# A change to a kernel

A Trainium2 kernel in Tile. Each change is traced through the code before it is run; then its result is given, and at the end why.

## The inputs

From the reference program:

~~~python
D_MODEL = 1024
BATCH = 1
SEQ = 512
DEPTH = 2
GRID_W = 64
CTX_LEN = 256
N_MIXERS = 2
N_ATTN_LAYERS = (DEPTH + N_MIXERS - 1) // N_MIXERS
N_RET_LAYERS = DEPTH // N_MIXERS
HEAD_DIM = 64
N_HEADS = D_MODEL // HEAD_DIM
N_KV_HEADS = N_HEADS // 4
GQA_GROUP = N_HEADS // N_KV_HEADS
WINDOW = 128
ATTN_BLOCK = 128
ATTN_PROJ = (N_HEADS + 2 * N_KV_HEADS) * HEAD_DIM
RET_HEADS = D_MODEL // 256
RET_QK_DIM = D_MODEL // RET_HEADS
RET_V_DIM = 2 * D_MODEL // RET_HEADS
RET_VWIDTH = 2 * D_MODEL
RET_CHUNK = 128
RET_PROJ = 2 * D_MODEL + 2 * RET_VWIDTH
D_FF = -(-8 * D_MODEL // (3 * 256)) * 256
ROPE_BASE = 10000.0
EPS = 1e-6
NEG_INF = -1e30
kernel_name = 'hybrid_swa_sink_retention_dit'
_drawn_inputs = setup_inputs
def setup_inputs(seed: int = 0) -> dict:
    key = jax.random.key(seed)
    ks = jax.random.split(key, 19)
    f32 = jnp.float32
    def nrm(k, shape, scale):
        return jax.random.normal(k, shape, f32) * scale
    gamma = 1.0 - 2.0 ** (-5.0 - np.arange(RET_HEADS))
    decay_init = jnp.asarray(np.log(gamma / (1.0 - gamma)), dtype=f32)
    return {
        'x': nrm(ks[0], (BATCH, SEQ, D_MODEL), 1.0),
        'c': nrm(ks[1], (BATCH, D_MODEL), 1.0),
        'ctx': nrm(ks[2], (BATCH, CTX_LEN, D_MODEL), 1.0),
        'c_ctx': nrm(ks[3], (D_MODEL,), 1.0),
        'ada_w': nrm(ks[4], (DEPTH, D_MODEL, 6 * D_MODEL), 0.5 * D_MODEL ** -0.5),
        'ada_b': nrm(ks[5], (DEPTH, 6 * D_MODEL), 0.02),
        'norm1_g': 1.0 + nrm(ks[6], (DEPTH, D_MODEL), 0.02),
        'norm2_g': 1.0 + nrm(ks[7], (DEPTH, D_MODEL), 0.02),
        'ffn_w_in': nrm(ks[8], (DEPTH, D_MODEL, 2 * D_FF), D_MODEL ** -0.5),
        'ffn_w_out': nrm(ks[9], (DEPTH, D_FF, D_MODEL), D_FF ** -0.5),
        'attn_w_qkv': nrm(ks[10], (N_ATTN_LAYERS, D_MODEL, ATTN_PROJ), D_MODEL ** -0.5),
        'attn_q_norm': 1.0 + nrm(ks[11], (N_ATTN_LAYERS, HEAD_DIM), 0.02),
        'attn_k_norm': 1.0 + nrm(ks[12], (N_ATTN_LAYERS, HEAD_DIM), 0.02),
        'attn_sink': nrm(ks[13], (N_ATTN_LAYERS, N_HEADS), 0.5),
        'attn_w_o': nrm(ks[14], (N_ATTN_LAYERS, N_HEADS * HEAD_DIM, D_MODEL), (N_HEADS * HEAD_DIM) ** -0.5),
        'ret_w_qkvg': nrm(ks[15], (N_RET_LAYERS, D_MODEL, RET_PROJ), D_MODEL ** -0.5),
        'ret_decay_logit': decay_init[None, None, :] + nrm(ks[16], (N_RET_LAYERS, 2, RET_HEADS), 0.01),
        'ret_gn_g': 1.0 + nrm(ks[17], (N_RET_LAYERS, RET_VWIDTH), 0.02),
        'ret_w_o': nrm(ks[18], (N_RET_LAYERS, RET_VWIDTH, D_MODEL), RET_VWIDTH ** -0.5),
    }
def setup_inputs(seed=0):
    import zlib
    import numpy as np
    out = dict(_drawn_inputs(seed))
    spreads = {}
    factors = {'norm1_g': 7.681,
     'norm2_g': 6.412,
     'attn_q_norm': 8.0,
     'attn_k_norm': 8.0,
     'attn_sink': 8.0,
     'ret_gn_g': 8.0}
    for name, (base, spread) in spreads.items():
        noise = np.random.default_rng([zlib.crc32(name.encode()), seed]).standard_normal(out[name].shape)
        drawn = base * np.exp(spread * noise) if base else spread * noise
        out[name] = jnp.asarray(drawn.astype(out[name].dtype))
    for name, factor in factors.items():
        out[name] = (out[name] * factor).astype(out[name].dtype)
    return out
~~~

## The kernel

This version passes the check below. Parts that the changes do not touch are left out, as marked.

~~~python
import math
from contextlib import ExitStack
import concourse.bass as bass
import concourse.tile as tile
from concourse import mybir
from concourse._compat import with_exitstack
F32 = mybir.dt.float32
F32R = mybir.dt.float32r
BF16 = mybir.dt.bfloat16
AF = mybir.ActivationFunctionType
ALU = mybir.AluOpType
P = 128
D = 1024
KT = D // P
SX = 512
SC = 256
HD = 64
NH = 16
NKV = 4
DFF = 2816
FT = DFF // P
FFN_GROUPS = (2, 4, 4, 4, 4, 4)
RH = 4
# ... lines 24 to 31 stand in the diff
C_QG = C_G + 32
C_KG = C_QG + 1
C_SINK = C_KG + 1
C_DEC = C_SINK + 16
C_GN = C_DEC + 8
C_EPS = C_GN + 16
C_C = C_EPS + 1
N_SMALL = C_C + 16
NM = 7
# ... lines 41 to 43 left out
def dit_kernel(ctx, tc, xT, cT, crow, small, consts, masks, tabs0, tabs1, jtab, adaQ, adaN, adaT, wst, out):
    nc = tc.nc
    mult, add, sub = ALU.mult, ALU.add, ALU.subtract
# ... lines 47 to 50 left out
    cp = ctx.enter_context(tc.tile_pool(name="cp", bufs=1, reuse_waits="tile"))
    rp = ctx.enter_context(tc.tile_pool(name="rp", bufs=1, reuse_waits="tile"))
    psJ = ctx.enter_context(tc.tile_pool(name="psJ", bufs=1, reuse_waits="tile", space=PSUM))
    def T(pool, cols, tag, bufs, dt=F32):
        return pool.tile([P, cols], dt, tag=tag, bufs=bufs, name=tag)
    def pj(n=512):
        return T(psJ, 512, "pj", 2)[:, :n]
    sm_t = cp.tile([P, N_SMALL], F32, name="small_sb")
    cst = cp.tile([P, 256], F32, name="const_sb")
    nc.sync.dma_start(sm_t, small)
    ident, bd = cst[:, 0:128], cst[:, 128:256]
    ones = cp.tile([P, P], F32, name="ones_sb")
    nc.gpsimd.memset(ones, 1.0)
    eps = sm_t[:, C_EPS:C_EPS + 1]
    mods = {(l, s): cp.tile([P, 6, 8], F32, name=f"mod{l}{s}") for l in range(2) for s in range(2)}
# ... lines 66 to 68 left out
    nc.vector.tensor_scalar(gm2, sm_t[:, C_G:C_G + 32], -2.0, None, op0=mult)
    qk_gain = cp.tile([P, 2], F32, name="qk_gain")
    nc.vector.tensor_scalar(qk_gain[:, 0:1], sm_t[:, C_QG:C_QG + 1], -0.25, None, op0=mult)
    nc.vector.tensor_scalar(qk_gain[:, 1:2], sm_t[:, C_KG:C_KG + 1], -2.0, None, op0=mult)
    nsink = cp.tile([P, NH], F32, name="nsink")
    nc.vector.tensor_scalar(nsink, sm_t[:, C_SINK:C_SINK + NH], -1.0, None, op0=mult)
    order = mybir.DependencyInfo(mybir.DependencyClass.NoSync, mybir.DependencyReason.DATA)
    turn = {"pre": None, "lnexp": [], "silu": []}
    def after(ins, others):
        for o in others:
            tc.add_manual_dep(ins.ins, o.ins.name, order, reason="table set turn")
    def ln_exp_turn():
        pre = nc.scalar.preload_act_table_set("natural_log_exp_and_others")
        after(pre, turn["silu"])
        turn.update(pre=pre, lnexp=[], silu=[])
    def lnexp(*args, **kw):
        ins = nc.scalar.activation(*args, **kw)
        after(ins, [turn["pre"]])
        turn["lnexp"].append(ins)
        return ins
    def silu(out_, in_):
        ins = nc.scalar.activation(out_, in_, AF.Silu)
        after(ins, turn["silu"][:1] or turn["lnexp"])
        turn["silu"].append(ins)
    def fold_gain(l, s, which, d0=0, d1=8):
        g0 = (2 * l + which) * 8
        nc.vector.scalar_tensor_tensor(acol[l, s, which][:, d0:d1], mods[l, s][:, 3 * which + 1, d0:d1], 1.0,
# ... lines 96 to 110 left out
    def next_w(pool, own=2, raw=None):
        raw = raw or w_raw()
        hi, lo = w_parts(pool, own)
        nc.scalar.copy(hi, raw)
        nc.vector.tensor_tensor(lo, raw, hi, op=sub)
        return hi, lo
    def mm3(o, w, x, first, last):
# ... lines 118 to 121 left out
        return nc.tensor.matmul(o, whi, xlo, start=False, stop=last)
# ... lines 123 to 125 left out
    def project_pair(ws, hs, os, between=None, at=2):
        for k in range(KT):
            for w, o in zip(ws, os):
                ins = mm3(o, (w[0][:, k * P:(k + 1) * P], w[1][:, k * P:(k + 1) * P]), hs[k], k == 0, k == KT - 1)
            if k == at and between:
                between([ins])
    def split(t, hi, lo):
        nc.scalar.copy(hi, t)
        return nc.vector.tensor_tensor(lo, t, hi, op=sub)
    def load_stream(s):
        res = []
        if s == 0:
            for k in range(KT):
                t = T(rp, 512, "res", 12)
                nc.sync.dma_start(t, xT[:, k, :])
                res.append(t)
        else:
            for k in range(0, KT, 2):
                t = T(rp, 512, "res", 12)
                nc.sync.dma_start(t.rearrange("p (a n) -> p a n", a=2), cT[:, k:k + 2, :])
                res += [t[:, 0:SC], t[:, SC:2 * SC]]
        return res
    def t_sq(n):
        return T(rp, 512, "sq", 2)[:, :n]
# ... lines 150 to 160 left out
    def add_square(s, k, t, c=slice(None), eng=nc.vector, tmp=t_sq, fresh=True):
# ... lines 162 to 166 left out
        ins = nc.scalar.activation(sq, t[:, c], AF.Square)
        eng.tensor_tensor(ssq[s][:, c], ssq[s][:, c], sq, op=add)
        return ins
    def rms(s, c=slice(None), bank=pj, behind=()):
        y = ssq[s][:, c]
        n = y.shape[1]
        tot = bank()[:, :n]
        after(nc.tensor.matmul(tot, ones, y, start=True, stop=True), behind)
        neg_half_rstd(y, t_sq(n), tot, D)
# ... lines 176 to 185 left out
    def modulate(l, s, which, k, res, h, c=slice(None), t=None, behind=()):
# ... lines 187 to 189 left out
        after(nc.vector.scalar_tensor_tensor(t, res[k][:, c], acol[l, s, which][:, k:k + 1], y, mult, mult), behind)
        hi, lo = h[0][:, c], h[1][:, c]
        b = mods[l, s][:, 3 * which, k:k + 1]
        nc.scalar.activation(hi, t, AF.Identity, bias=b)
        return nc.vector.scalar_tensor_tensor(lo, t, b, hi, add, sub)
    def norm_mod(l, s, which, res):
        h = []
        for k in range(KT):
            h.append(h_tiles(s))
            last = modulate(l, s, which, k, res, h[k])
        return h, last
    def gated_add(s, l, part, d, o, res):
        return nc.vector.scalar_tensor_tensor(res[d], o, mods[l, s][:, part, d:d + 1], res[d], mult, add)
    def cond_rows(pool):
        cr = T(pool, 2048, "crow", 1)
        nc.sync.dma_start(cr, crow.broadcast_to([P, 2048]))
        for i in range(2):
            silu(cr[:, i * 1024:(i + 1) * 1024], cr[:, i * 1024:(i + 1) * 1024])
        return cr
    def ada_tile(l, part, d, streams, cr, behind, room, w=None):
        j = part * 8 + d
        if w is None:
            w = T(room, 1024, "adaw", 1 if l else 3)
        (nc.gpsimd if l else nc.sync).dma_start(w, adaT[l, j])
        for s in streams:
            junk = T(rp, 1024, "y0", 1, BF16) if l else T(room, 1024, "junk", 1, BF16)
            after(nc.vector.tensor_tensor_reduce(junk, w, cr[:, s * 1024:(s + 1) * 1024], 1.0,
                                                 sm_t[:, C_ADAB + l * 48 + j:C_ADAB + l * 48 + j + 1], mult, add,
                                                 mods[l, s][:, part, d:d + 1]), behind)
    A = ExitStack()
    psA = A.enter_context(tc.tile_pool(name="psA", bufs=1, reuse_waits="tile", space=PSUM))
    hpool[0] = A.enter_context(tc.tile_pool(name="hA", bufs=1, reuse_waits="tile", side="right"))
    pT = lambda: T(psA, 512, "pT", 2)
    pO = lambda: T(psA, 512, "pO", 1)
    nc.sync.dma_start(cst, consts)
    def cond_columns(pool):
        t = T(pool, 256, "ccol", 1).rearrange("p (k c) -> p k c", c=32)
        nc.vector.memset(t, 0.0)
        silu(t[:, :, 0:2], sm_t[:, C_C:C_C + 16].rearrange("p (k s) -> p k s", s=2))
        return t
    ccol = cond_columns(hpool[0])
    ln_exp_turn()
    def unit_load(u):
        w = []
        for kk in range(4):
            w.append(T(st_p, 1024, "adan", 8))
            nc.sync.dma_start(w[kk], adaN[u, kk])
        return [t[:, a * 512:(a + 1) * 512] for t in w for a in range(2)]
    def ada_unit(u, w, bank=pT, ccol=ccol):
        part, d0 = u // 2, u % 2 * 4
        o = bank()[:, 0:P]
        for k in range(KT):
            for j in range(4):
                nc.tensor.matmul(o[32 * j:32 * j + 32, :], ccol[:, k, :], w[k][:, j * P:(j + 1) * P],
                                 start=k == 0, stop=k == KT - 1)
        rows = t_sq(P)
        nc.scalar.copy(rows, o)
        def finish():
            t = bank()[:, 0:P]
            nc.tensor.transpose(t, rows, ident)
            tv = t.rearrange("p (j c) -> p c j", c=32)
            for s in range(2):
                nc.vector.tensor_tensor(mods[0, s][:, part, d0:d0 + 4], tv[:, s, :],
                                        sm_t[:, C_ADAB + 4 * u:C_ADAB + 4 * u + 4], op=add)
        return finish
# ... lines 255 to 260 left out
    def ada_quarter(q, w, fill):
        o = pT()[:, 0:256]
        for part in range(2):
            for k2 in range(4):
                for j in range(4):
                    k = 2 * k2 + j // 2
                    c0 = (k % 4) * 256 + j % 2 * P
                    nc.tensor.matmul(o[32 * j:32 * j + 32, part * P:(part + 1) * P], ccol[:, k, :],
                                     w[2 * part + k // 4][:, c0:c0 + P], start=k2 == 0, stop=k2 == 3)
        rows = t_sq(256)
        nc.scalar.copy(rows, o)
        fill()
        t = pT()[:, 0:256]
        for part in range(2):
            nc.tensor.transpose(t[:, part * P:(part + 1) * P], rows[:, part * P:(part + 1) * P], ident)
        tv = t.rearrange("p (f h d c) -> p c h f d", f=2, h=2, d=2)
        bias = sm_t[:, C_ADAB:C_ADAB + 16].rearrange("p (f d) -> p f d", f=2)[:, :, 2 * q:2 * q + 2]
        def columns(s):
            col = mods[0, s][:, 0:2, 2 * q:2 * q + 2]
            nc.vector.tensor_tensor(col, tv[:, s, 0], bias, op=add)
            nc.vector.tensor_tensor(col, tv[:, s, 1], col, op=add)
# ... lines 282 to 296 left out
    def split_w(pool):
        wkv.append((T(pool, 1024, "whi", 2, F32R), T(pool, 1024, "wlo", 2, F32R)))
        nc.scalar.copy(wkv[-1][0], raw[len(wkv) - 1])
    def split_low():
        i = lows.pop(0)
# ... lines 302 to 304 left out
    res0 = [load_stream(0), None]
# ... lines 306 to 310 left out
    res0[1] = load_stream(1)
# ... lines 312 to 317 left out
    for i, mt in enumerate(mtmp):
# ... lines 319 to 323 left out
    kvv = [T(ps_v, 512, "kvv", 3) for _ in range(3)]
    def busy(n):
        nc.tensor.matmul(kvv[2][:, :n], ones, res0[0][0][:, :n], start=True, stop=True)
    def squares0(s):
        for k in range(KT):
            add_square(s, k, res0[s][k], tmp=(t_sq, lambda n: T(st_p, SC, "sc", 2)[:, :n])[s])
    def stats0(s):
        squares0(s)
        rms(s, bank=pT)
    def hidden0(s, *ks, between=()):
        y, ts = ssq[s], []
        for k in ks:
# ... lines 336 to 342 left out
            nc.scalar.activation(h[s][k][0], ts[-1], AF.Identity, bias=mods[0, s][:, 0, k:k + 1])
        for b in between:
            b()
        for k, t in zip(ks, ts):
            nc.vector.scalar_tensor_tensor(h[s][k][1], t, mods[0, s][:, 0, k:k + 1], h[s][k][0], add, sub)
    def keys(s, q):
        for j in range(2):
            o = kvx[j] if s == 0 else kvc[:, j * SC:(j + 1) * SC]
            for i, (a, b) in enumerate(((0, 0), (1, 0), (0, 1))):
                for k in (2 * q, 2 * q + 1):
                    last = nc.tensor.matmul(o, wkv[j][a][:, k * P:(k + 1) * P], h[s][k][b],
                                            start=k + i == 0 and (s == 0 or j == 0),
                                            stop=k == KT - 1 and i == 2, skip_group_check=s == 1)
        return last
    def values(s, q, tiles=None):
        first = None
        for t in tiles or ((0, 1, 2, 3), (4, 5))[s]:
            tok = slice((t - 4 * s) * P, (t - 4 * s) * P + P)
            o = kvv[t // 2][:, t % 2 * 256:t % 2 * 256 + 256]
            for k in (2 * q, 2 * q + 1):
                cs = slice((k % 4) * 256, (k % 4) * 256 + 256)
                (whi, wlo), (hi, lo) = wkv[2 + q // 2], h[s][k]
                for i, (a, b) in enumerate(((hi, whi), (hi, wlo), (lo, whi))):
                    ins = nc.tensor.matmul(o, a[:, tok], b[:, cs], start=k + i == 0 and t % 2 == 0,
                                           stop=k == KT - 1 and i == 2, skip_group_check=True)
                    first = first or ins
        return first
    with tc.manual_schedule(engines={mybir.EngineType.PE, mybir.EngineType.DVE, mybir.EngineType.Activation}):
# ... lines 371 to 378 left out
        keys(0, 0)
# ... lines 380 to 386 left out
        rms(1, bank=pT)
        keys(0, 1)
# ... lines 389 to 395 left out
        c1 = ada_quarter(3, wq[3], lambda: keys(1, 0))
# ... lines 397 to 399 left out
        keys(1, 1)
        hidden0(0, 6, 7)
        c1 = ada_unit(UNITS[0], wu[0])
        keys(0, 2)
# ... lines 404 to 409 left out
        for i, mt in enumerate(mtmp):
            nc.vector.tensor_copy(mask[:, 4 * i * P:4 * i * P + mt.shape[1]], mt)
        c1 = ada_unit(UNITS[2], wu[2])
        keys(1, 2)
        c1()
        keys(0, 3)
        last_key = keys(1, 3)
# ... lines 417 to 422 left out
    kn = [T(ap, 1024, "tt", TTB)[:, :512] for _ in range(3)]
    ksq = [T(ap, 656, "pr", PRB)[:, :512] for _ in range(3)]
    off_grid(ap, 16)
    for a, b, o in zip(kn, ksq, (kvx[0], kvc, kvx[1])):
        nc.scalar.activation(b, o, AF.Square)
        nc.scalar.activation(a, o, AF.Identity, scale=qk_gain[:, 1:2])
    def rope_key(t):
        yy = T(ap, 656, "pr", PRB)[:, :512]
# ... lines 431 to 434 left out
    def key_factor(i):
        tot = pT()
        nc.tensor.matmul(tot, bd, ksq[i], start=True, stop=True)
        y = T(ap, 656, "pr", PRB)[:, :512]
        neg_half_rstd(y, ksq[i], tot, HD)
        nc.vector.tensor_tensor(kn[i], kn[i], y, op=mult)
    def key_parts(e, src, tag="k", bufs=8):
        k1, k2 = T(akv, 512, tag, bufs, F32R), T(akv, 512, tag, bufs, F32R)
        src = src[64 * e:64 * e + 64, :]
        nc.scalar.copy(k1[0:64, :], src)
        nc.scalar.copy(k2[64:128, :], src)
# ... lines 446 to 450 left out
    def make_q(j, raw=None):
        w = next_w(ap, 1, raw)
        qs = T(ap, 48, "qs", 4)[:, 0:36].rearrange("p (f n) -> p f n", f=3)
        sqs, o = [], [None, None]
        def part(s, k0, k1):
# ... lines 456 to 459 left out
        def shape(s):
            n = NTOK[s]
            sq, qn = t_sq(n), t_hn(n)
# ... lines 463 to 476 left out
            nc.scalar.copy(qa[0:64, :], qn[0:64, :])
            nc.scalar.copy(qb[64:128, :], qn[64:128, :])
# ... lines 479 to 482 left out
        def norms():
            tot = pj(12)
            for s, sq in enumerate(sqs):
# ... lines 486 to 492 left out
            for e in range(2):
                hd = 2 * j + e
                nc.vector.tensor_scalar(ue[:, e], ue[:, e], nsink[:, hd:hd + 1], -4.0 / HD, op0=mult, op1=mult)
                stats[hd] = qs
        def first():
            part(0, 0, 5)
        def second():
            part(0, 5, KT)
            shape(0)
            part(1, 0, 3)
        def third():
            part(1, 3, KT)
# ... lines 505 to 507 left out
    q0 = make_q(0, q0_raw)
    with tc.manual_schedule(engines={mybir.EngineType.PE}):
        after(values(0, 2), [last_key])
# ... lines 511 to 529 left out
    for t in range(6):
        v = T(akv, 256, "v", 6)
        nc.scalar.copy(v, kvv[t // 2][:, t % 2 * 256:t % 2 * 256 + 256])
        vt.append(v)
    psS.close()
    psA2 = At.enter_context(tc.tile_pool(name="psA2", bufs=1, reuse_waits="tile", space=PSUM))
    pS = lambda n=512: T(psA2, 512, "S2", 3)[:, :n]
# ... lines 537 to 539 left out
    class Block:
        def __init__(self, g, s, b):
            self.g, self.s, self.b = g, s, b
            self.lk = list(range(max(0, b - 1), min(4, b + 2))) if s == 0 else []
            ck = [4, 5]
            self.keys = ck + self.lk if s == 0 and b == 3 else self.lk + ck
            self.pr, self.tt = [], []
        def score(self, i):
            g, s, b, n = self.g, self.s, self.b, len(self.keys) * P
            hd, nl = 4 * g + i, len(self.lk) * P
            if i % 2 == 0:
                self.st = T(ap, 16, "stat", 4)
            st, c = self.st, 2 * (b + 4 * s)
            qt = q[hd, s][:, b * P:(b + 1) * P]
            pt = T(ap, 656, "pr", PRB)[:, :n + 1]
            top = stats[hd][:, 1, c + hd % 2:c + hd % 2 + 1]
            nc.gpsimd.tensor_copy(pt[:, n:n + 1], top)
            lo, x0 = st[:, i % 2:i % 2 + 1], self.lk[0] * P if nl else 0
            if nl == 384:
                runs = [(nl, SC, 5 * P, [(0, SC, kc)]), (0, nl, 2 * P, [(0, nl, kx)])]
            elif nl == 0:
                runs = [(0, SC, 5 * P, [(0, SC, kc)])]
            elif b == 0:
                runs = [(0, n, 3 * P, [(0, nl, kx), (nl, SC, kc)])]
            else:
                runs = [(0, n, 0, [(0, SC, kc), (SC, nl, kx)])]
            for c0, w, m0, parts in runs:
                bank = pS()[:, :w]
# ... lines 568 to 574 stand in the diff
            if i % 2 == 0:
                return
            y = stats[hd][:, 0, c:c + 2]
            nc.vector.scalar_tensor_tensor(st[:, 2:4], st[:, 0:2], -1.0, y, mult, mult)
            for e in range(2):
                pt = self.pr[i - 1 + e]
                lnexp(pt, pt, AF.Exp, scale=y[:, e:e + 1], bias=st[:, 2 + e:3 + e], accum_out=st[:, 4 + e:5 + e])
            nc.vector.reciprocal(st[:, 6:8], st[:, 4:6])
# ... lines 583 to 602 stand in the diff
            if n % 2 and ki == n - 1:
                return t[:, 0:512].rearrange("p (j e q) -> p e j q", j=2, e=2)[:, e]
            return t.rearrange("p (j k e q) -> p k e j q", j=2, k=2, e=2)[:, ki % 2, e]
        def output(self):
            g, s, b = self.g, self.s, self.b
            O = pO()[:, :256]
            for ki, t in enumerate(self.keys):
                vg = vt[t][:, g * HD:(g + 1) * HD]
                f, l = ki == 0, ki == len(self.keys) - 1
                for e in range(2):
                    ins = nc.tensor.matmul(O[64 * e:64 * e + 64, :], vg, self.moving(ki, e), start=f, stop=l)
                    if f:
                        tc.add_manual_dep(ins.ins, self.last.ins.name, run_dep, reason="value products in one run")
            if g == NKV - 1:
                if b == 0:
                    for e in range(2):
                        o_t[s][2 * g + e] = h_tiles(s)
                for e in range(2):
                    hi, lo = o_t[s][2 * g + e]
                    cs = slice(b * P, b * P + P)
                    split(O[:, e * P:e * P + P], hi[:, cs], lo[:, cs])
                return
            if b % 2 == 0:
# ... lines 626 to 641 stand in the diff
            for bp in range(2):
                cs = slice(bp * 256, bp * 256 + 256)
                split(o_raw[g, 0, bp][:, e * 256:e * 256 + 256], hi[:, cs], lo[:, cs])
            o_t[0][2 * g + e] = (hi, lo)
            oc = t_h(1)
            split(o_raw[g, 1, 0][:, e * 256:e * 256 + 256], oc[:, 0:SC], oc[:, SC:])
            o_t[1][2 * g + e] = (oc[:, 0:SC], oc[:, SC:])
    for piece in make_q(1):
        piece()
# ... lines 651 to 654 left out
    dec = sm_t[:, C_DEC:C_DEC + 8]
# ... lines 656 to 667 left out
    for k in range(NTERM - 1, 0, -1):
        nc.vector.scalar_tensor_tensor(t3, t3, 1.0 / (2 * k + 1), t2, add, mult)
    nc.vector.scalar_tensor_tensor(t3, t3, 1.0, t1, add, mult)
    nc.vector.tensor_scalar(t1, dec, 0.0, None, op0=ALU.min)
    nc.vector.scalar_tensor_tensor(lg, t3, -2.0, t1, mult, add)
    dcol = cp.tile([P, 4, RH], F32, name="dcol")
    nc.vector.tensor_scalar(dcol[:, 0, :], lg[:, 0:4], 128.0, None, op0=mult)
    nc.vector.tensor_scalar(dcol[:, 1, :], lg[:, 4:8], 640.0, None, op0=mult)
# ... lines 676 to 694 stand in the diff
        raw, hi, lo = w_raw(), [], []
        for c in range(2):
            hi.append(T(akv, 512, "k", 8, F32R))
# ... lines 698 to 705 stand in the diff
        for k in range(k0, k1):
            mm3(begun[s, d], wo[d][k], o_t[s][k], k == 0, k == KT - 1)
        if k1 < KT:
            return None
# ... lines 710 to 721 stand in the diff
    At.close()
    AK.close()
    PLAIN, ADA_FROM = 2, 4
    WIDE = SX + SC
    THIRDS = (slice(0, 384), slice(384, WIDE))
# ... lines 727 to 744 stand in the diff
            ws = slice(c0 + k * P, c0 + (k + 1) * P)
            (whi, wlo), (xhi, xlo) = (t[:, ws] for t in b), a(k)
            for i, (p, r) in enumerate(((whi, xhi), (wlo, xhi), (whi, xlo))):
                nc.tensor.matmul(o, p, r, start=first and k + i == 0, stop=k == 3 and i == 2,
                                 skip_group_check=not first)
    def quarter_sums(g, u):
        l_, r_ = slice(0, 512), slice(512, 1024)
        nc.vector.tensor_tensor(g[:, l_], u[:, l_], g[:, l_], op=sub)
# ... lines 753 to 758 left out
    psF = F.enter_context(tc.tile_pool(name="psF", bufs=1, reuse_waits="tile", space=PSUM))
    Q = ExitStack()
    hq = Q.enter_context(tc.tile_pool(name="hq", bufs=1, reuse_waits="tile", side="right"))
    fp = F.enter_context(tc.tile_pool(name="fp", bufs=1, reuse_waits="tile"))
    quarter = lambda: T(hq, 768, "aq", 20, F32R)
    parts = lambda t: (t[:, 0:384], t[:, 384:768])
    bank = lambda n: T(psF, 512, n, 2)[:, 0:384]
    fp32 = [T(ep, 2 * WIDE, "act", 5) for _ in range(4)]
    tm = [fp32[k % 4][:, k // 4 * WIDE:(k // 4 + 1) * WIDE] for k in range(KT)]
    A = {(k, 0): parts(T(ep, 768, "aq", 8, F32R)) for k in range(KT)}
    A.update({(k, 1): parts(quarter()) for k in range(KT)})
    def latent_shape():
        h1 = THIRDS[0]
        for k in range(KT):
            t, b, (hi, lo) = tm[k], mods[0, 0][:, 3, k:k + 1], A[k, 0]
            nc.vector.scalar_tensor_tensor(t[:, 0:SX], xr[k], acol[0, 0, 1][:, k:k + 1], ssq[0], mult, mult)
            nc.scalar.activation(hi, t[:, h1], AF.Identity, bias=b)
            nc.vector.scalar_tensor_tensor(lo, t[:, h1], b, hi, add, sub)
    def context_shape(behind):
        rms(1, behind=behind)
        for k in range(KT):
            for s, c in ((0, slice(0, SX)), (1, slice(SX, WIDE))):
                t = tm[k][:, c]
                if s:
                    nc.vector.scalar_tensor_tensor(t, cres[k], acol[0, 1, 1][:, k:k + 1], ssq[1], mult, mult)
                nc.scalar.activation(t, t, AF.Identity, bias=mods[0, s][:, 3, k:k + 1])
# ... lines 785 to 810 left out
    def project_half(w, i, tag):
        o = bank(tag)
# ... lines 813 to 824 left out
    def first_two(w, w1):
        a, ts = new_act(), []
        for i in range(2):
            X, Y = bank("X"), bank("Y")
            project_pair(w, [A[k, i] for k in range(KT)], (X, Y), None if i else context_shape)
            t = t_sq(384)
# ... lines 831 to 838 left out
    def ada_next(behind):
        if ada_q and f >= ADA_FROM:
            ada_tile(*ada_q.pop(0), cr, [behind], fp)
    def seven():
# ... lines 843 to 856 left out
        if cr:
            ada_next(half)
        X, Y, Z = bank("X"), bank("Y"), bank("Z")
        c11, c12, c22, c21 = t_hn(384), t_hn(384), t_sq(384), t_sq(384)
        a = new_act()
        product(Y, operand["11"], b11, 0, True)
        nc.scalar.copy(c11, Y)
# ... lines 864 to 867 left out
        nc.scalar.copy(c12, Y)
        product(Z, operand[1], t1, 0, True)
        nc.scalar.copy(c21, Z)
        product(Y, operand[3], b3, 0, False)
        nc.scalar.copy(c22, Y)
# ... lines 873 to 879 left out
    streams = ((0, xr, slice(0, SX)), (1, cres, slice(SX, WIDE)))
    def square_and_stats(s, d, t):
        add_square(s, d, t, eng=(nc.vector, nc.gpsimd)[s])
# ... lines 883 to 889 left out
    def output(acts, final):
        gsz = len(acts)
        nd = 1024 // (gsz * P)
        w = []
        def one(s, res, c, d):
            while len(w) * nd <= d:
                w.append(spare_w() if final and len(w) == 2 else next_w(fp, 1, raw_turn()))
            wd = w[d // nd]
            o = bank("Z")[:, 0:SC] if s else pj()
            for k in range(gsz):
                c0 = k * nd * P + (d % nd) * P
                mm3(o, (wd[0][:, c0:c0 + P], wd[1][:, c0:c0 + P]),
                    (acts[k][:, c], acts[k][:, c.start + WIDE:c.stop + WIDE]), k == 0, k == gsz - 1)
            ins = gated_add(s, 0, 5, d, o, res)
            if cr and not final and s == 0 and d % 2:
                ada_next(ins)
            if final:
                square_and_stats(s, d, res[d])
        if final:
            for st in streams:
                for d in range(KT):
                    one(*st, d)
        else:
            for d in range(KT):
                for st in streams:
                    one(*st, d)
    def unit(u):
        w = [T(hq, 768, "aq", 20)[:, 0:512] for _ in range(KT - 4 * (u == 11))]
# ... lines 918 to 920 left out
        for k in range(KT):
            nc.sync.dma_start(w[k], adaN[u, k // 2][:, k % 2 * 512:k % 2 * 512 + 512])
# ... lines 923 to 929 left out
    cr = None
    latent_shape()
    first = first_two([next_w(fp, 1), next_w(fp, 1)], [next_w(fp, 1), spare_w()])
    columns = cond_columns(hq)
    ends = [unit(10), unit(11)]
    token_sums()
    f, prev = 0, None
    for gsz in FFN_GROUPS:
        acts = []
        for i in range(gsz):
            if f < PLAIN:
                acts.append(first[f])
                if f == 1:
                    ends.pop(0)()
            else:
                if f == PLAIN:
                    last_sum()
                a, end = seven()
                acts.append(a)
                if f == PLAIN:
                    ends.pop(0)()
                    cr = cond_rows(fp)
                if i or f == PLAIN + 2:
                    ada_next(end)
            if i == 0 and prev is not None:
                output(prev, False)
            f += 1
        prev = acts
    assert not ada_q
    Q.close()
    H = ExitStack()
    hpool[0] = H.enter_context(tc.tile_pool(name="hR", bufs=1, reuse_waits="tile", side="right"))
    wsel[0] = 0
    output(prev, True)
# ... lines 964 to 971 left out
    qa = R.enter_context(tc.tile_pool(name="qa", bufs=1, reuse_waits="tile"))
    qp = R.enter_context(tc.tile_pool(name="qp", bufs=1, reuse_waits="tile"))
    W4 = lambda n: T(psR, 512, n, 2)
    h_sum = [(T(hS, 512, "sA", 16, F32R), T(hS, 512, "sA", 16, F32R)) for _ in range(KT)]
    h_first = [T(hpool[0], 512, "aq", 12, F32R) for _ in range(4)]
    h_rest = [(T(hpool[0], 512, "aq", 12, F32R), T(hpool[0], 512, "aq", 12, F32R)) for _ in range(4)]
# ... lines 978 to 995 left out
    def token_sums(hm, part, sh2, sums, behind=()):
        q1, q2 = HALVES
        shift = mods[1, 0][:, part]
        nc.vector.tensor_tensor(sh2[:, 0:4], shift[:, 0:4], shift[:, 4:8], op=add)
        for k in range(4):
            t1, t2 = hm[k], hm[k + 4]
            after(nc.vector.scalar_tensor_tensor(t2[:, q2], t1[:, q2], sh2[:, k:k + 1], t2[:, q2], add, add), behind)
# ... lines 1003 to 1005 left out
            for i, t in enumerate((t2, t1)):
                last = split(t, *sums[2 * k + i])
        return last
# ... lines 1009 to 1013 left out
    def latent_norm(ks, behind=()):
        b, y = mods[1, 0], ssq[0]
        for k in ks:
            hm.append(t_qk(F32))
            t = hm[k]
            after(nc.vector.scalar_tensor_tensor(t, xr[k], acol[1, 0, 0][:, k:k + 1], y, mult, mult), behind)
# ... lines 1020 to 1024 left out
    def context_norm(behind):
        rms(1, bank=pj, behind=behind)
        h, last = norm_mod(1, 1, 0, cres)
        h_ctx.extend(h)
        return last
    def context_half(i):
        return lambda k: h_ctx[4 * i + k]
    def product_q(o, a, w, first):
        for k in range(4):
            xhi, xlo = a(k)
            for e in range(2):
                ws = slice(k * 256 + e * P, k * 256 + e * P + P)
                for i, (p, r) in enumerate(((w[0], xhi), (w[1], xhi), (w[0], xlo))):
                    ins = nc.tensor.matmul(o[:, e * SC:(e + 1) * SC], p[:, ws], r, start=first and k + e + i == 0,
                                           stop=k == 3 and i == 2, skip_group_check=True)
        return ins
    def product_v(os, a, w, first, tiles=(0, 1)):
        for t in tiles:
            o = os[t]
            tok = slice(t * P, t * P + P)
            for k in range(4):
                whi, wlo = (p[:, k % 2 * 512:k % 2 * 512 + 512] for p in w[k // 2])
                xhi, xlo = (x[:, tok] for x in a(k))
                for i, (p, r) in enumerate(((xhi, whi), (xhi, wlo), (xlo, whi))):
                    ins = nc.tensor.matmul(o, p, r, start=first and k + i == 0, stop=k == 3 and i == 2,
                                           skip_group_check=not first)
        return ins
    def rope_pair(o, cos1, sin1):
        res = []
        for op, f0, f1 in ((sub, cos1, sin1), (add, sin1, cos1)):
            a, b = t_hn(SX), t_sq(SX)
# ... lines 1056 to 1062 left out
    def strips(hd, behind=()):
        jt = T(qp, 1152, "rj", 1)
        nc.sync.dma_start(jt, jtab)
        lf, lb = lg[:, hd:hd + 1], lg[:, 4 + hd:5 + hd]
        nlb = dcol[:, 3, hd:hd + 1]
        dx, dcx, dt_ = T(qa, 896, "dx", 1), T(qa, 640, "dcx", 1), t_hn(256)
        after(lnexp(dx[:, 512:896], jt[:, 128:512], AF.Exp, scale=lf), behind)
        lnexp(dx[:, 0:384], jt[:, 0:384], AF.Exp, scale=nlb, bias=dcol[:, 2, hd:hd + 1])
# ... lines 1071 to 1074 left out
        lnexp(dcx, jt[:, 0:640], AF.Exp, scale=lf, bias=dcol[:, 0, hd:hd + 1])
        for c in (slice(0, 320), slice(320, 640)):
            e = t_hn(320)
            lnexp(e, jt[:, c], AF.Exp, scale=nlb, bias=dcol[:, 1, hd:hd + 1])
# ... lines 1079 to 1084 left out
    def first_weights_v(hd):
        return [split_chunk(chunk(chunk_base + 16 * hd + 4 + i)) for i in range(2)]
    def values_first(w):
        Y = [W4("Z"), W4("Z")]
        ins = product_v(Y, quarter_of("11"), w, True, (0,))
        product_v(Y, quarter_of("11"), w, True, (1,))
        vt = [T(rp, 512, "res", 12) for _ in range(4)]
        for t in range(2):
            nc.scalar.copy(vt[t], Y[t])
        return w, Y, vt, ins
# ... lines 1095 to 1101 left out
    b11, Yv, vt, ins = values_first(b11)
    normed = context_norm([ins])
    for hd in range(RH):
        bq = chunk_base + 16 * hd
        bv, bg = bq + 4, bq + 8
        def other_values():
# ... lines 1108 to 1112 left out
            c = cv if hd else context_values(b11)
            product_v(c, context_half(1), b21, False)
            vt.extend((T(rp, 512, "y0", 1), T(qp, 512, "vc", 1)))
            for t in range(2):
                nc.scalar.copy(vt[4 + t], c[t])
        if hd == 0:
            other_values()
        k11, k21 = split_chunk(chunk(bq)), split_chunk(chunk(bq + 1))
        if hd == 0:
# ... lines 1122 to 1125 left out
        kt, qt = [[T(qa, 512, "gate", 4) for _ in range(2)] for _ in range(2)]
        halves = lambda o: enumerate((o[:, 0:SC], o[:, SC:2 * SC]))
        product_q(Y, quarter_of("11"), k11, True)
        for e, o in halves(Y):
            nc.scalar.copy(kt[e][:, HALVES[0]], o)
# ... lines 1131 to 1149 left out
        for e, o in halves(Y):
            nc.scalar.copy(qt[e][:, HALVES[0]], o)
        product_q(Y2, quarter_of(1), w1, True)
        for e, o in halves(Y2):
            nc.scalar.copy(qt[e][:, HALVES[1]], o)
        product_q(Y, quarter_of(3), w3, False)
        for e, o in halves(Y):
            nc.vector.tensor_tensor(qt[e][:, HALVES[1]], qt[e][:, HALVES[1]], o, op=add)
        product_q(Y2, quarter_of(4), w22, False)
        for e, o in halves(Y2):
            nc.vector.tensor_tensor(qt[e][:, HALVES[0]], qt[e][:, HALVES[0]], o, op=add)
        product_q(Y, quarter_of("22"), w4, False)
        for e, o in halves(Y):
            nc.scalar.copy(kt[e][:, HALVES[1]], o)
        qh = rope_pair(qt, cos1, sin1)
        if hd:
# ... lines 1166 to 1181 left out
        gate = [T(qa, 512, "gate", 4) for _ in range(4)]
        product_v(Yv, quarter_of(2), w2, False)
        for t in range(2):
            nc.scalar.copy(gate[t], Yv[t])
        product_v(Yv, quarter_of(3), w3, False)
        for t in range(2):
            nc.scalar.copy(gate[2 + t], Yv[t])
        def last_values(t):
            product_v(Yv, quarter_of("22"), w4, False, (t,))
            nc.scalar.copy(vt[2 + t], Yv[t])
# ... lines 1192 to 1233 left out
        last = hd == RH - 1
# ... lines 1235 to 1238 left out
        if hd:
# ... lines 1240 to 1256 left out
        if not last:
            dx, dcx = strips(hd + 1)
# ... lines 1259 to 1262 left out
        yt = [(t_qk(), t_qk()) for _ in range(4)]
        def transposes(i):
            if not tps:
                tps.extend((W4("X"), W4("X"), W4("Y"), W4("Y")))
            for n in (2 * i, 2 * i + 1):
                for e in range(4):
                    nc.tensor.transpose(tps[e][:, n * P:(n + 1) * P], gate[n][:, e * P:(e + 1) * P], ident)
        def turned(c):
            for e, (hi, lo) in enumerate(yt):
                gn = sm_t[:, C_GN + hd * 4 + e:C_GN + hd * 4 + e + 1]
# ... lines 1273 to 1276 left out
        if last:
# ... lines 1278 to 1283 left out
        if not last:
            b11, Yv, vt, ins = values_first(first_weights_v(hd + 1))
# ... lines 1286 to 1289 left out
        wpos[0] = chunk_base + 16 * hd + 12
        w = []
        def out_tile(d, c, tags="XY"):
            while len(w) * 2 <= d:
                w.append(next_w(qp))
# ... lines 1295 to 1299 left out
            return nc.vector.scalar_tensor_tensor(xr[d][:, c], oo, mods[1, 0][:, 2, d:d + 1], xr[d][:, c], mult, add)
        if hd < RH - 1:
# ... lines 1302 to 1304 left out
        w += [next_w(qp) for _ in range(4)]
# ... lines 1306 to 1309 left out
        def first_weights(room, behind=()):
            raw = w_raw()
            hi, lo = room()
            ahead.append((hi, lo))
            after(nc.scalar.copy(hi, raw), behind)
# ... lines 1315 to 1317 left out
        hm = [T(hM, 512, "hm", 8) for _ in range(KT)]
        off_grid(hX, 16)
        hx = [(T(hX, 512, "hx", 16, F32R), T(hX, 512, "hx", 16, F32R)) for _ in range(KT)]
        off_grid(hX, 48)
        done = []
        def second_norm(k, c, behind=()):
            return modulate(1, 0, 1, k, xr, hx[k], c, hm[k][:, c], behind)
        ln_exp_turn()
        for i, c in ((0, HALVES[1]), (1, HALVES[0])):
            for d in range(KT):
                ins = out_tile(d, c, "XY" if i else "jZ")
                add_square(0, d, xr[d], c, eng=(nc.vector, nc.gpsimd)[i], fresh=i == 0)
# ... lines 1330 to 1336 left out
                if i == 1 and d > 1:
                    done.append(second_norm(d - 2, HALVES[1], [ins]))
                if i == 1 and d > 3:
                    after(ins, done[d - 4:d - 3])
        done += [second_norm(k, HALVES[1]) for k in (KT - 2, KT - 1)]
        for _ in range(2):
            first_weights(hW_parts, done[5:6])
    def second_half(behind):
        rms(0, HALVES[0], behind=behind)
# ... lines 1346 to 1349 left out
    psF = F.enter_context(tc.tile_pool(name="psF", bufs=1, reuse_waits="tile", space=PSUM))
    fa = F.enter_context(tc.tile_pool(name="fa", bufs=1, reuse_waits="tile"))
    fp = F.enter_context(tc.tile_pool(name="fp", bufs=1, reuse_waits="tile"))
# ... lines 1353 to 1355 left out
    sA = [(T(fp, 512, "sA", 16, F32R), T(fp, 512, "sA", 16, F32R)) for _ in range(KT)]
# ... lines 1357 to 1362 left out
    def finish(go, uo):
        act, t = new_act(), t_hn(SX)
        silu(t, go)
        nc.vector.tensor_tensor(t, t, uo, op=mult)
        split(t, *act)
        return act
# ... lines 1369 to 1381 left out
    def seven():
# ... lines 1383 to 1391 left out
        X, Y, Z = (T(psF, 512, n, 2)[:, 0:SC] for n in "XYZ")
# ... lines 1393 to 1415 left out
    def output(acts, final):
        gsz = len(acts)
        nd = 1024 // (gsz * P)
        w = []
        for d in range(KT):
            while len(w) * nd <= d:
                w.append(next_w(fp, 4))
            wd = w[d // nd]
            o = pj()
            for k in range(gsz):
                c0 = k * nd * P + (d % nd) * P
                mm3(o, (wd[0][:, c0:c0 + P], wd[1][:, c0:c0 + P]), acts[k], k == 0, k == gsz - 1)
            gated_add(0, 1, 5, d, o, xr)
            if final:
                nc.sync.dma_start(out[:, d, :], xr[d])
# ... lines 1431 to 1451 left out
def _weight_stream(np, qkv, wo0, ffn_in, ffn_out, qkvg, wo1):
# ... lines 1453 to 1466 left out
    def ffn(w_in, w_out):
        def output(f0, gsz):
            nd = 1024 // (gsz * P)
            rows = w_out[f0 * P:(f0 + gsz) * P].reshape(gsz, P, D).transpose(1, 0, 2)
            for i in range(D // (nd * P)):
                ch.append(rows[:, :, i * nd * P:(i + 1) * nd * P].reshape(P, 1024))
# ... lines 1473 to 1484 left out
    for hd in range(RH):
# ... lines 1486 to 1491 left out
        rows = wo1[512 * hd:512 * hd + 512].reshape(4, P, D).transpose(1, 0, 2)
# ... lines 1493 to 1504 left out
def _tables(np):
# ... lines 1506 to 1517 left out
    cr, sr, cc, sc = _angles(np, 64)
# ... lines 1519 to 1521 left out
    cr, sr, cc, sc = _angles(np, 256)
# ... lines 1523 to 1529 left out
def _layout(np, x, c, ctx, c_ctx, ada_w, ada_b, norm1_g, norm2_g, ffn_w_in, ffn_w_out, attn_w_qkv,
# ... lines 1531 to 1548 left out
    adaN = np.ascontiguousarray(ada_w[0].reshape(4, 2, P, 12, 512).transpose(3, 0, 2, 1, 4).reshape(12, 4, P, D))
# ... lines 1550 to 1555 left out
def kernel(**inputs):
# ... lines 1557 to 1562 left out
    for name, a in arrs.items():
        arrays[f"in_{name}_dram"] = a
        args.append(nc.dram_tensor(f"in_{name}_dram", a.shape, mybir.dt.from_np(a.dtype),
                                   kind="ExternalInput").ap())
    args.append(nc.dram_tensor("out_0_dram", (P, KT, SX), F32, kind="ExternalOutput").ap())
# ... lines 1568 to 1572 left out
~~~

## The check

Each version is built for the chip and then run in the instruction-level simulator with its race detector on. The run must end, and the outputs must be finite and agree with the reference within bounds. A version can fail by a data race, a semaphore race, a deadlock, NaN or inf, wrong values, a read of memory that it has not written, or a refusal by the build. The simulator fills memory that was never written with NaN and refuses most reads of bytes that still belong to an earlier tile. Tile gives a tile its slot at its first write; tiles of one tag take their slots in the order in which the code first writes them, while other ready work may be reordered; a deadlock over slots is found when the kernel is built.

## Change 1, to the kernel above

~~~diff
--- before.py
+++ after.py
@@ -24,8 +24,7 @@
 EPS = 1e-6
 UNITS = (4, 5, 8, 6)
 WO_ORDER = [(0, d) for d in range(3, KT)] + [(1, d) for d in range(4, KT)]
-WO_ADA = {(0, 3): 1, (0, 4): 2, (0, 5): 2, (0, 6): 2, (0, 7): 1}
-SPLIT_AT = (2, 4)
+LAG = 2
 HALVES = (slice(0, 256), slice(256, 512))
 C_ADAB = 0
 C_G = C_ADAB + 96
@@ -568,7 +567,7 @@
                 for p0, pw, kk in parts:
                     for r in range(2):
                         keys = kk[g][r] if kk is kc else kk[g][r][:, x0:x0 + pw]
-                        nc.tensor.matmul(bank[:, p0:p0 + pw], qt, keys, start=r == 0, stop=r == 1)
+                        self.scored = nc.tensor.matmul(bank[:, p0:p0 + pw], qt, keys, start=r == 0, stop=r == 1)
                 nc.vector.tensor_tensor_reduce(pt[:, c0:c0 + w], bank, mask[:, m0:m0 + w], 1.0, top, add, ALU.min, lo)
                 top = lo
             self.pr.append(pt)
@@ -583,20 +582,21 @@
             for e in range(2):
                 pt = self.pr[i - 1 + e]
                 nc.gpsimd.tensor_scalar(pt[:, :n], pt[:, :n], st[:, 6 + e:7 + e], 1.0, op0=mult, op1=mult)
-        def turn(self, kis, heads, eng):
+        def turn(self, kis, heads, eng, behind=()):
             tp = pT()
             for i, (ki, hd) in enumerate((ki, hd) for ki in kis for hd in heads):
-                nc.tensor.transpose(tp[:, i * P:(i + 1) * P], self.pr[hd][:, ki * P:(ki + 1) * P], ident)
+                ins = nc.tensor.transpose(tp[:, i * P:(i + 1) * P], self.pr[hd][:, ki * P:(ki + 1) * P], ident)
+                if i == 0:
+                    after(ins, behind)
             while len(self.tt) <= kis[0] // 2:
                 self.tt.append(T(ap, 1024, "tt", TTB))
             dst = self.tt[kis[0] // 2][:, heads[0] * 256:heads[0] * 256 + 512]
             self.last = nc.scalar.copy(dst, tp) if eng == 0 else nc.vector.tensor_copy(dst, tp)
-        def turns(self):
+        def turns(self, p, behind):
             n = len(self.keys)
-            for p in range(2):
-                for ki in range(0, n - 1, 2):
-                    self.turn((ki, ki + 1), (2 * p, 2 * p + 1), ki // 2 % 2)
-            if n % 2:
+            for ki in range(0, n - 1, 2):
+                self.turn((ki, ki + 1), (2 * p, 2 * p + 1), ki // 2 % 2, () if ki else behind)
+            if p and n % 2:
                 self.turn((n - 1,), (0, 1, 2, 3), 0)
         def moving(self, ki, e):
             n, t = len(self.keys), self.tt[ki // 2]
@@ -626,16 +626,6 @@
                 o_raw[g, s, b // 2] = T(rp, 512, "res", 12)
             dst = o_raw[g, s, b // 2].rearrange("p (e b q) -> p e b q", e=2, b=2)[:, :, b % 2, :]
             nc.vector.tensor_copy(dst, O.rearrange("p (e q) -> p e q", e=2))
-    def attend(g, s, b, *fills):
-        blk = Block(g, s, b)
-        for i in range(4):
-            blk.score(i)
-        for f in fills[:1]:
-            f()
-        blk.turns()
-        for f in fills[1:]:
-            f()
-        blk.output()
     def split_o(g):
         for e in range(2):
             hi, lo = t_h(0), t_h(0)
@@ -676,19 +666,9 @@
     nc.vector.tensor_scalar(dcol[:, 2, :], lg[:, 4:8], 384.0, None, op0=mult)
     nc.vector.tensor_scalar(dcol[:, 3, :], lg[:, 4:8], -1.0, None, op0=mult)
     latent, context = ([(s, b) for b in range(n)] for s, n in ((0, 4), (1, 2)))
-    for g in range(NKV - 1):
-        for i, (s, b) in enumerate(latent + context):
-            attend(g, s, b)
-            if i in (1, 3):
-                for piece in make_q(2 * g + 2 + i // 3):
-                    piece()
-            if (g, i) == SPLIT_AT:
-                split_o(0)
-                split_o(1)
-    split_o(2)
-    xr = load_stream(0)
-    cres = load_stream(1)
-    streams = ((0, xr), (1, cres))
+    streams = []
+    def load_streams():
+        streams.extend(((0, load_stream(0)), (1, load_stream(1))))
     def cut(w):
         return [tuple(t[:, k * P:(k + 1) * P] for t in w) for k in range(KT)]
     def key_room_w():
@@ -698,8 +678,7 @@
             lo.append(T(akv, 512, "k", 8, F32R))
             split(raw[:, 512 * c:512 * c + 512], hi[c], lo[c])
         return [(hi[k // 4][:, k % 4 * P:k % 4 * P + P], lo[k // 4][:, k % 4 * P:k % 4 * P + P]) for k in range(KT)]
-    wo = [cut(next_w(ap, 1)), cut(next_w(ap, 1)), key_room_w(), cut(next_w(ap, 1))]
-    begun = {}
+    wo, begun = [], {}
     def out_part(s, d, k0, k1, bank=pj):
         if k0 == 0:
             begun[s, d] = bank(NTOK[s])
@@ -710,12 +689,58 @@
         ins = gated_add(s, 0, 2, d, begun[s, d], streams[s][1])
         add_square(s, d, streams[s][1][d])
         return ins
-    early = [(0, 0, 0, 3), (0, 0, 3, 6), (1, 0, 0, KT), (1, 1, 0, KT), (1, 2, 0, KT), (0, 1, 0, 6)]
-    for (s, b), part in zip(context + latent, early):
-        fills = [lambda: out_part(*part)]
-        if (s, b) == latent[-1]:
-            fills.append(lambda: out_part(1, 3, 0, KT, pS))
-        attend(NKV - 1, s, b, *fills)
+    def unit_half(u, c):
+        part, o, w = u // 2, pT()[:, 0:P], []
+        for k in range(4 * c, 4 * c + 4):
+            w.append(T(ap, 512, "q", 9))
+            nc.sync.dma_start(w[-1], adaN[u, k // 2][:, k % 2 * 512:k % 2 * 512 + 512])
+        for k in range(4):
+            for j in range(4):
+                nc.tensor.matmul(o[32 * j:32 * j + 32, :], ccol[:, 4 * c + k, :], w[k][:, j * P:(j + 1) * P],
+                                 start=k == 0, stop=k == 3)
+        rows = t_sq(P)
+        nc.scalar.copy(rows, o)
+        def finish():
+            t = pT()[:, 0:P]
+            nc.tensor.transpose(t, rows, ident)
+            tv = t.rearrange("p (j c) -> p c j", c=32)
+            for s in range(2):
+                col = mods[0, s][:, part, 4:8]
+                nc.vector.tensor_tensor(col, tv[:, s, :], col if c else sm_t[:, C_ADAB + 4 * u:C_ADAB + 4 * u + 4], op=add)
+        ends.append(finish)
+    ends = []
+    end = lambda: ends.pop(0)()
+    weight = lambda room=None: wo.append(room() if room else cut(next_w(ap, 1)))
+    steps = {}
+    for g in range(NKV - 1):
+        a, b = make_q(2 * g + 2), make_q(2 * g + 3)
+        for r, fs in ((0, a[0:1]), (2, a[1:2]), (3, a[2:4]), (5, b[0:1]), (8, b[1:2]), (9, b[2:3]), (10, b[3:4])):
+            steps[12 * g + r] = list(fs)
+    steps[34].append(lambda: split_o(0))
+    steps[35] = [lambda: split_o(1), weight]
+    last = {1: [lambda: unit_half(7, 0)], 2: [lambda: split_o(2), load_streams, lambda: out_part(0, 0, 0, 4), end],
+            3: [lambda: unit_half(7, 1), weight], 4: [lambda: out_part(0, 0, 4, 6), end],
+            5: [lambda: unit_half(9, 0), lambda: weight(key_room_w)], 6: [end, lambda: out_part(1, 0, 0, KT)],
+            7: [lambda: unit_half(9, 1), weight], 8: [end, lambda: out_part(1, 1, 0, KT)],
+            10: [lambda: out_part(1, 2, 0, KT)], 11: [lambda: out_part(0, 1, 0, 3)],
+            12: [lambda: out_part(0, 1, 3, 6)], 13: [lambda: out_part(1, 3, 0, KT, pS)]}
+    steps.update({12 * (NKV - 1) + r: fs for r, fs in last.items()})
+    blocks = [Block(g, s, b) for g in range(NKV) for s, b in (latent + context if g < NKV - 1 else context + latent)]
+    for i in range(2 * len(blocks) + LAG):
+        behind = ()
+        if i < 2 * len(blocks):
+            blk = blocks[i // 2]
+            blk.score(i % 2 * 2)
+            behind = [blk.scored]
+            blk.score(i % 2 * 2 + 1)
+        j = i - LAG
+        if j >= 0:
+            blk = blocks[j // 2]
+            blk.turns(j % 2, behind)
+        for f in steps.get(i, ()):
+            f()
+        if j >= 0 and j % 2:
+            blk.output()
     out_part(0, 2, 0, 6, pS)
     for d in range(3):
         out_part(0, d, 6, KT)
@@ -727,18 +752,14 @@
     E = ExitStack()
     ep = E.enter_context(tc.tile_pool(name="ep", bufs=1, reuse_waits="tile"))
     wo_p = A.enter_context(tc.tile_pool(name="wo", bufs=1, reuse_waits="tile"))
-    ada_wo = [(part, d) for part in (3, 4) for d in range(4, KT)]
     for wsel[0] in (0, 2, 3, 1):
         wo.append(cut(next_w(wo_p)))
-    cr = cond_rows(wo_p)
+    (_, xr), (_, cres) = streams
     for s, d in WO_ORDER:
-        ins = out_part(s, d, 0, KT)
-        for _ in range(WO_ADA.get((s, d), 0)):
-            ada_tile(0, *ada_wo.pop(0), (0, 1), cr, [ins], wo_p)
+        out_part(s, d, 0, KT)
         if (s, d) == (1, 4):
             ln_exp_turn()
             rms(0)
-    assert not ada_wo
     A.close()
     def product(o, a, b, c0, first):
         for k in range(4):
~~~

### Trace

1. Hunks in order.
- Constants: `WO_ADA` and `SPLIT_AT` go, `LAG = 2` comes.
- `score`: keeps the last score matmul in `self.scored` (tag `S2`, 3 banks).
- `turn`/`turns`: one head pair per call, first transpose ordered by `behind` (tags `pT` 2, `tt`, `pr`).
- `attend` removed.
- Group loop removed; `streams` becomes a list filled by `load_streams` (tag `res` 12).
- `wo` starts empty.
- New `unit_half` (tag `q` 9, `pT`, `sq` 2), `steps`, `last`, and the loop over half blocks.
- After the pools close: `cond_rows`, `ada_wo` and their `ada_tile` calls go.

2. Loop bounds. There are 4 groups of 6 blocks, 24 blocks and 48 halves, so `range(50)` gives i = 0..49. Block m scores at 2m and 2m+1, turns at 2m+2 and 2m+3, and outputs at 2m+3. At i = 0, 1, j is negative and only scores run. At i = 49, j = 47 outputs block 23. The largest key in `last` is 13, giving 49, so every step executes.

3. Transposes by half. For n = 5, p = 0 gives `turn((0,1),(0,1))` and `turn((2,3),(0,1))`, into columns 0:512 of `tt[0]` and `tt[1]`. p = 1 writes 512:1024 and then `turn((4,), (0,1,2,3), 0)` fills `tt[2]` 0:512, which `moving` reads for the last odd key. For n = 2 the range is just ki = 0; for n = 4 it is 0 and 2. Every column read in `output` is written, and `self.last` is a p = 1 copy, as before.

4. Can `behind` close a cycle? The transposes for half i-2 wait for the first head's score matmul of half i. That needs at most two of three `S2` banks, hence the reduces of half i-1, hence `pr` slots for it. Tiles still live then: halves i-2 and i-1, four tiles; with an odd n and i odd, also half i-3, since the last turn reads all four heads. That is six. `PRB` is not printed. The key stage takes three `ksq` tiles plus a temporary. A cycle would need `PRB` below six; the lines do not settle it, and nothing printed indicates so few.

5. `make_q` is called for 2 to 7 while `steps` is built, so `next_w(ap, 1, raw)` emits six weight splits before any block. Does a later split destroy an earlier weight? If `w_parts` makes a new tile each time, a slot passes on only after all accessors of the earlier tile, including those traced later. The body of `w_parts` is left out; `split_w` and `key_room_w`, which are printed, allocate through `T`. Blocked copies hold back their own tag's successors and what depends on them, and the uses of q2, q3 and so on do not depend on the later splits. The stream order stays q2..q7, then wo 0, 1, 2, 3, as before.

6. Pieces of `make_q`. Group g runs its first pair at r = 0, 2, 3 and the second at r = 5, 8, 9, 10. The next group's first score is r = 12, so `stats` and `q` are written first. `pj` has two banks: `first` opens one, `second` finishes it with `shape(0)` and opens the other, `norms` takes the free one. The two `sq` tiles live until `norms`; no other `t_sq` call falls between in group steps. The exact tuple returned is left out; slices `2:4` and `3:4` cover three or four pieces.

7. Split and residual reads. `split_o(0)` at 34 and `split_o(1)` at 35 follow outputs at i = 13 and 25. They also follow the last projection, q7's `third` at step 33, so the hidden tiles `t_h` may replace are no longer read. Group 2's last block is 17 and outputs at 37; `split_o(2)` is at 38. `load_streams` comes right after it in that step, so the nine `o_raw` tiles of `res` have all their readers traced before the twelve new tiles need slots.

8. Output products. Context blocks 18 and 19 output at 39 and 41; `out_part(1, 0, 0, KT)` at 42 reads all eight parts after that. `out_part(0, 0, 0, 4)` at 38 needs latent parts 0..3 from splits 0 and 1; `4, 6` at 40 needs split 2. Weights: `wo[0]` at 35, `wo[1]` at 39, `wo[2]` at 41, `wo[3]` at 43; uses are 38, 44, 46 and 49. `begun[0,0]` holds one `pj` from 38, the context products pass through the other, and `begun[0,1]` takes it at 47. `(1,3)` at 49 uses `pS`, when no score remains.

9. `unit_half`. `adaN[u, k // 2][:, k % 2 * 512:...]` matches `unit_load`, where tile kk, half a is k = 2kk+a. Units 7 and 9 are parts 3 and 4, columns 4..7: exactly the removed `ada_wo`. Bias column 4u equals part*8 + 4. Each half starts at k == 0 and stops at k == 3, in a separate `pT` tile. The four j outputs occupy different 32-partition quadrants, and the Trainium skill says one accumulation start clears the bank only in the quadrants written, so they do not disturb one another. The first finish writes bias plus sum, the second adds `col`; `ends` is pushed and popped alternately, 37/38, 39/40, 41/42, 43/44.

10. Slots and operands of it. `rows` is one of two `sq` tiles; the `out_part` calls run between `rows` and its finish are partial and return before `add_square`. The four `q` tiles per call are released in k order, so even one free slot suffices. `ccol` is a tile of the pool in `A`, which closes later. The vector adds take one PSUM input each, which is legal.

11. Removed `cond_rows`. `ln_exp_turn()` at (1, 4) now finds an empty `turn["silu"]`; the preload names the set already in use. Its new `lnexp` calls still follow it, and the later Silu follows those. The later `cr` is set to `None` and then to new rows. `mods` for parts 3 and 4 are written earlier than before, so any later gain fold reads them complete.

12. Names. `streams`, `ends`, `f`, `last` and `end` are rebound later only after their closures have run. `(_, xr), (_, cres) = streams` precedes each printed direct use of `xr` and `cres`.

13. Weighing. No step ends in a certain fault. The riskiest new access is the early weight split of `make_q` 5 to 7, closed if weights are fresh tiles with slot release after all readers; next is the `behind` order against `PRB`. The expectation is a pass, with a build deadlock or wrong values as the residual risk.

Verdict before the run: it passes the check (chance of passing: 73 in 100).

### Result

The version passed the check. It also gave the right result on a Trainium2 chip.

## Why change 1 passed

A near version read memory that it had not written, or went out of bounds:

~~~text
RuntimeError: Attempt to read data for sbuf tensor res_3338 (id: 452) accessed memory that's potentially conflicting with
  - res_154 (line 55, id: 46)
~~~

From that version to this one:

~~~diff
--- before.py
+++ after.py
@@ -26,5 +26,4 @@
 WO_ORDER = [(0, d) for d in range(3, KT)] + [(1, d) for d in range(4, KT)]
 LAG = 2
-SPLIT_AT = (2, 4)
 HALVES = (slice(0, 256), slice(256, 512))
 C_ADAB = 0
@@ -720,5 +719,5 @@
     steps[34].append(lambda: split_o(0))
     steps[35] = [lambda: split_o(1), weight]
-    last = {1: [lambda: split_o(2), load_streams, lambda: unit_half(7, 0)], 2: [lambda: out_part(0, 0, 0, 4), end],
+    last = {1: [lambda: unit_half(7, 0)], 2: [lambda: split_o(2), load_streams, lambda: out_part(0, 0, 0, 4), end],
             3: [lambda: unit_half(7, 1), weight], 4: [lambda: out_part(0, 0, 4, 6), end],
             5: [lambda: unit_half(9, 0), lambda: weight(key_room_w)], 6: [end, lambda: out_part(1, 0, 0, KT)],
~~~

The place most easily broken is the order inside one trip of the half-block loop: `for f in steps.get(i, ())` runs before `blk.output()`. Group 2's last block, context b == 1, is number 17, so its output comes at i = 37, after that trip's steps. That output writes columns of `o_raw[2, 1, 0]` which `split_o(2)` reads in full through `[:, e * 256:e * 256 + 256]`: with `dst` viewed as (e b q), b == 1 is the upper 128 of each 256.

The passing line puts `split_o(2), load_streams` under key `2`, trip 38, so the write is traced first and the split depends on it.

The near version put both under key `1`, trip 37. There the split was traced before the write, and half of each slice still held the slot's previous tile. The message fits: a read of `res_3338` met bytes of `res_154`. That `res_3338` is `o_raw[2, 1, 0]` is likely; the message does not name the instruction. The deciding rule, that the simulator refuses most reads of bytes that still belong to an earlier tile, comes from the check's description and the message.

The trace in hindsight. Step 7 decided it: "outputs at 37; `split_o(2)` is at 38" recounts correctly, 2·17 + 3 = 37 and 36 + 2 = 38. It did not say that steps run ahead of `output` within a trip, so one trip earlier would break, and step 13 ranked other risks first.

Step 2 has one false clause: at i = 0 not only scores run. `for f in steps.get(i, ())` is not under `j >= 0`, so the first piece of `make_q(2)`, `steps[0]`, runs there as well. The verdict does not rest on it. 

Steps 4, 5 and 6 rested on left-out lines: `PRB`, the body of `w_parts`, and the tuple that `make_q` returns. Step 7's claim about `t_h` was partly a guess. The pass settles that the build meets no slot deadlock and that the early weight splits keep values right; the chip run agrees on the result.

To carry over. When straight-line calls become a step table keyed by trip, check for each step whether it runs before or after the producer within that same trip, and whether the tile it reads is fully written by then, including the last partial write.
